# A change to a kernel

A Trainium2 kernel in Tile for eight cores. Each change is traced through the code before it is run; then its result is given, and at the end why.

## The inputs

From the reference program:

~~~python
D_MODEL = 1024
BATCH = 1
SEQ = 512
DEPTH = 1
GRID_W = 64
NA_HEADS = 8
NA_HEAD_DIM = 64
NA_WIN_H_MAX = 8
NA_WIN_W = 16
NA_WIDTH = NA_HEADS * NA_HEAD_DIM
MLA_HEADS = 8
MLA_Q_RANK = 384
MLA_KV_RANK = 256
MLA_NOPE_DIM = 64
MLA_ROPE_DIM = 32
MLA_V_DIM = 64
MLA_WIDTH = MLA_HEADS * MLA_V_DIM
ROPE_BASE = 10000.0
Q_BLOCK = 128
MIX_WIDTH = NA_WIDTH + MLA_WIDTH
IN_PROJ_WIDTH = 3 * NA_WIDTH + MLA_Q_RANK + MLA_KV_RANK + MLA_ROPE_DIM
PEER_HEADS = 8
PEER_N_KEYS = 128
PEER_N_EXPERTS = PEER_N_KEYS * PEER_N_KEYS
PEER_KEY_DIM = 256
PEER_TOPK = 16
PEER_CHUNK = 128
PLE_DIM = 256
DN_ALPHA = float((2 * DEPTH) ** 0.25)
DN_BETA = float((8 * DEPTH) ** -0.25)
LN_EPS = 1e-5
kernel_name = "hybrid_na_mla_peer_deepnorm_block"
_drawn_inputs = setup_float32
def setup_float32(seed: int = 0) -> dict:
    key = jax.random.key(0)
    ks = jax.random.split(key, 24)
    f32 = jnp.float32
    nrm = lambda k, shape, sc: jax.random.normal(k, shape, f32) * sc
    D = D_MODEL
    qd = MLA_NOPE_DIM + MLA_ROPE_DIM
    return {
        "x": nrm(ks[0], (BATCH, SEQ, D), 1.0),
        "p": nrm(ks[1], (DEPTH, BATCH, SEQ, PLE_DIM), 1.0),
        "emb_ln_g": 1.0 + nrm(ks[2], (D,), 0.02),
        "emb_ln_b": nrm(ks[3], (D,), 0.02),
        "w_in": nrm(ks[4], (DEPTH, D, IN_PROJ_WIDTH), D ** -0.5),
        "mla_q_norm_g": 1.0 + nrm(ks[5], (DEPTH, MLA_Q_RANK), 0.02),
        "mla_kv_norm_g": 1.0 + nrm(ks[6], (DEPTH, MLA_KV_RANK), 0.02),
        "w_uq": nrm(ks[7], (DEPTH, MLA_Q_RANK, MLA_HEADS * qd), MLA_Q_RANK ** -0.5),
        "w_ukv": nrm(ks[8], (DEPTH, MLA_KV_RANK, MLA_HEADS * (MLA_NOPE_DIM + MLA_V_DIM)), MLA_KV_RANK ** -0.5),
        "na_rpb": nrm(ks[9], (DEPTH, NA_HEADS, 2 * NA_WIN_H_MAX - 1, 2 * NA_WIN_W - 1), 0.5),
        "w_o": nrm(ks[10], (DEPTH, MIX_WIDTH, D), MIX_WIDTH ** -0.5 * DN_BETA),
        "ln1_g": 1.0 + nrm(ks[11], (DEPTH, D), 0.02),
        "ln1_b": nrm(ks[12], (DEPTH, D), 0.02),
        "peer_w_q": nrm(ks[13], (DEPTH, D, PEER_HEADS * PEER_KEY_DIM), D ** -0.5),
        "peer_sub_keys": nrm(ks[14], (DEPTH, 2, PEER_N_KEYS, PEER_KEY_DIM // 2), (PEER_KEY_DIM // 2) ** -0.5),
        "peer_u": nrm(ks[15], (DEPTH, PEER_N_EXPERTS, D), D ** -0.5),
        "peer_v": nrm(ks[16], (DEPTH, PEER_N_EXPERTS, D), DN_BETA * PEER_HEADS ** -0.5),
        "ple_w": nrm(ks[17], (DEPTH, PLE_DIM, D), PLE_DIM ** -0.5 * DN_BETA),
        "ple_gate_w": nrm(ks[18], (DEPTH, D, D), D ** -0.5),
        "ple_gate_b": nrm(ks[19], (DEPTH, D), 0.02),
        "ln2_g": 1.0 + nrm(ks[20], (DEPTH, D), 0.02),
        "ln2_b": nrm(ks[21], (DEPTH, D), 0.02),
    }
def setup_float32(seed=0):
    import zlib
    import numpy as np
    out = dict(_drawn_inputs(seed))
    spreads = {}
    factors = {'mla_q_norm_g': 8.0,
     'mla_kv_norm_g': 8.0,
     'ple_gate_b': 28.182,
     'ln2_g': 8.746,
     'ln2_b': 8.128,
     'na_rpb': 4.672}
    for name, (base, spread) in spreads.items():
        noise = np.random.default_rng([zlib.crc32(name.encode()), seed]).standard_normal(out[name].shape)
        drawn = base * np.exp(spread * noise) if base else spread * noise
        out[name] = __import__('jax').numpy.asarray(drawn.astype(out[name].dtype))
    for name, factor in factors.items():
        out[name] = (out[name] * factor).astype(out[name].dtype)
    return out
def setup_inputs():
    return {k: jnp.asarray(v).astype(jnp.bfloat16) for k, v in setup_float32(0).items()}
~~~

## The kernel

This version passes the check below.

~~~python
import ml_dtypes
import numpy as np
import concourse.bass as bass
import concourse.tile as tile
from concourse import mybir
from concourse.kernels.custom_comms.mesh import tile_mesh_allgather_device, tile_mesh_alltoall_device
BF = mybir.dt.bfloat16
HF = mybir.dt.float16
F32 = mybir.dt.float32
I32 = mybir.dt.int32
AF = mybir.ActivationFunctionType
ALU = mybir.AluOpType
AX = mybir.AxisListType
GROUPS = [list(range(8))]
ALL = ("core_a", "core_b", "hbm")
ALPHA = float(2 ** 0.25)
EPS = 1e-5
NEG = -1.0e30
AG = "R P F -> S P R F"
def input_shard_spec():
    return {
        "x": (None, ALL, None),
        "p": (None, None, ALL, None),
        "na_rpb": (None, ALL, None, None),
        "w_uq": (None, None, ALL),
        "w_ukv": (None, None, ALL),
        "peer_w_q": (None, None, ALL),
        "peer_u": (None, ALL, None),
        "peer_v": (None, ALL, None),
    }
def _rope_tables():
    t = np.arange(512)
    row = (t // 64).astype(np.float32)
    col = (t % 64).astype(np.float32)
    inv = (10000.0 ** (-np.arange(0, 16, 2, dtype=np.float32) / 16)).astype(np.float32)
    ang = np.concatenate([row[:, None] * inv[None], col[:, None] * inv[None]], axis=-1)
    return np.cos(ang).astype(np.float32), np.sin(ang).astype(np.float32)
def _consts():
    cos, sin = _rope_tables()
    cexp = np.repeat(cos, 2, axis=1)
    sexp = np.repeat(sin, 2, axis=1)
    sexp[:, 0::2] *= -1.0
    scale = 96.0 ** -0.5
    cs = np.concatenate([np.full((64, 512), scale, np.float32), cexp.T * scale, sexp.T * scale], axis=0)
    krt = np.concatenate([cexp, sexp], axis=1)
    z = np.zeros((31, 128), np.float32)
    for j in range(31):
        z[j, 78 - j] = 1.0
    q = np.arange(64)
    start = np.clip(q - 8, 0, 48)
    k = np.arange(64)
    ok = (k[None] >= start[:, None]) & (k[None] < start[:, None] + 16)
    mask = np.where(ok, 0.0, NEG).astype(np.float32)
    code = []
    for i in range(16):
        n = 16 if i == 0 else 8 if i == 1 else 5 if i < 4 else 3 if i < 8 else 1
        code += [i * 16 + j for j in range(n)]
    sel = np.zeros((8, 128, 64), np.float32)
    for c in range(8):
        sel[c, (c % 2) * 64 + np.arange(64), np.arange(64)] = 1.0
    return dict(
        sel=sel.reshape(1024, 64).astype(ml_dtypes.bfloat16),
        ident=np.eye(128, dtype=np.float32).astype(ml_dtypes.bfloat16),
        cs=np.ascontiguousarray(cs.astype(np.float32)),
        krt=np.ascontiguousarray(krt.astype(np.float32)),
        z=z.astype(ml_dtypes.bfloat16),
        mask=mask,
        code=np.broadcast_to(np.array(code, np.float32), (128, 54)).copy(),
    )
def kernel(tc, ins, outs):
    nc = tc.nc
    C = {k: nc.inline_tensor(v, name="cst_" + k) for k, v in _consts().items()}
    V, S, T, P, D = nc.vector, nc.scalar, nc.tensor, nc.gpsimd, nc.sync
    PS = bass.MemoryType.PSUM
    def allgather(out, in_):
        tile_mesh_allgather_device(tc, out, in_, AG, replica_groups=GROUPS)
    def alltoall(out, in_):
        tile_mesh_alltoall_device(tc, out, in_, replica_groups=GROUPS)
    PE, DVE, ACT, SP = (mybir.EngineType.PE, mybir.EngineType.DVE, mybir.EngineType.Activation, mybir.EngineType.SP)
    with tc.manual_schedule(engines={PE, DVE, ACT, SP}):
        _body(tc, nc, ins, outs, C, V, S, T, P, D, PS, allgather, alltoall)
def _body(tc, nc, ins, outs, C, V, S, T, P, D, PS, allgather, alltoall):
    pers = tc.alloc_tile_pool(name="pers", bufs=1)
    rA = tc.alloc_tile_pool(name="rA", bufs=1)
    rB = tc.alloc_tile_pool(name="rB", bufs=1)
    rU = tc.alloc_tile_pool(name="rU", bufs=1)
    rC = tc.alloc_tile_pool(name="rC", bufs=1)
    ps = tc.alloc_tile_pool(name="ps", bufs=2, space=PS)
    xo = pers.tile([64, 1024], BF, name="xo")
    D.dma_start(out=xo[:], in_=ins["x"][0, :, :])
    ident = pers.tile([128, 128], BF, name="ident")
    rpb = pers.tile([15, 31], BF, name="rpb")
    D.dma_start(out=rpb[:], in_=ins["na_rpb"][0, 0, :, :])
    zt = rC.tile([31, 128], BF, name="zt")
    D.dma_start(out=zt[:], in_=C["z"][:])
    mask = rC.tile([64, 64], F32, name="mask")
    prow = pers.tile([16, 128], BF, name="prow")
    prow2 = pers.tile([21, 128], BF, name="prow2")
    def load_rows(eng, dst, key, r0, n):
        src = ins[key]
        src = src[:] if len(src.shape) == 1 else src[0, :]
        eng.dma_start(out=dst[r0:r0 + n, :], in_=src.rearrange("(k p) -> k p", p=128))
    load_rows(S, prow, "emb_ln_g", 0, 8)
    S.dma_start(out=ident[:], in_=C["ident"][:])
    load_rows(S, prow, "emb_ln_b", 8, 8)
    mhalf = pers.tile([64, 1], F32, name="mhalf")
    V.memset(mhalf[:], -0.5)
    warm = pers.tile([64, 1], F32, name="warm")
    S.activation(warm[:], mhalf[:], AF.Square)
    for key, r0, n in (("ln1_g", 0, 8), ("ln1_b", 8, 8), ("mla_q_norm_g", 16, 3), ("mla_kv_norm_g", 19, 2)):
        load_rows(S, prow2, key, r0, n)
    wB = rC.tile([128, 8, 672], BF, name="wB")
    for g in range(2):
        D.dma_start(out=wB[:, 4 * g:4 * g + 4, :],
                    in_=ins["w_in"][0, 512 * g:512 * g + 512, 1536:2208].rearrange("(k p) c -> p k c", p=128))
    D.dma_start(out=mask[:], in_=C["mask"][:])
    pid = nc.sync.partition_id()
    wA = rC.tile([128, 8, 192], BF, name="wA")
    def load_wa(j):
        D.dma_start(out=wA[:, :, 64 * j:64 * j + 64],
                    in_=ins["w_in"][0].rearrange("(k p) c -> p k c", p=128)[:, :, bass.ds(pid * 64 + 512 * j, 64)])
    load_wa(0)
    load_wa(1)
    krt = pers.tile([64, 64], F32, name="krt")
    D.dma_start(out=krt[:], in_=C["krt"][bass.ds(pid * 64, 64), :])
    sel = pers.tile([128, 64], BF, name="sel")
    D.dma_start(out=sel[:], in_=C["sel"][bass.ds(pid * 128, 128), :])
    ones = pers.tile([1, 64], BF, name="ones")
    P.memset(ones[:], 1.0)
    kmask = pers.tile([128, 2], I32, name="kmask")
    P.memset(kmask[:, 0:1], -128)
    P.memset(kmask[:, 1:2], -256)
    kidx = pers.tile([128, 128], I32, name="kidx")
    P.iota(kidx[:], pattern=[[1, 128]], base=0, channel_multiplier=0)
    io16 = pers.tile([128, 16, 64], BF, name="io16")
    P.iota(io16[:], pattern=[[1, 16], [0, 64]], base=0, channel_multiplier=0, allow_small_or_imprecise_dtypes=True)
    io2 = pers.tile([128, 128, 2], BF, name="io2")
    P.iota(io2[:], pattern=[[1, 128], [0, 2]], base=0, channel_multiplier=0, allow_small_or_imprecise_dtypes=True)
    identh = pers.tile([128, 128], HF, name="identh")
    V.tensor_copy(identh[:], ident[:])
    def ln_stats(src, st, i):
        V.bn_stats(out=st[:, i, :], in_=src[:, 512 * i:512 * i + 512])
    def ln_apply(src, st, nm, dt):
        mv = pers.tile([64, 2], F32, name=nm + "mv")
        V.bn_aggr(out=mv[:], in_=st[:])
        rs = pers.tile([64, 1], F32, name=nm + "rs")
        V.tensor_scalar(out=rs[:], in0=mv[:, 1:2], scalar1=EPS, scalar2=None, op0=ALU.add)
        P.tensor_tensor(out=rs[:], in0=rs[:], in1=mhalf[:], op=ALU.pow)
        y = pers.tile([64, 1024], dt, name=nm + "y", tag="ly" if nm != "l1" else "l1y")
        V.tensor_scalar(out=y[:], in0=src[:], scalar1=mv[:, 0:1], scalar2=rs[:, 0:1], op0=ALU.subtract, op1=ALU.mult)
        return y
    def affine_rows(y, g, b, nm):
        o = pers.tile([64, 1024], F32, name=nm)
        P.tensor_tensor(out=o[:], in0=y[:], in1=g[:], op=ALU.mult)
        P.tensor_tensor(out=o[:], in0=o[:], in1=b[:], op=ALU.add)
        return o
    def transpose_rows(y, gcol, bcol, nm, dt):
        o = pers.tile([128, 8, 64], dt, name=nm)
        for h, (k0, k1) in enumerate(((0, 5), (5, 8))):
            pt = ps.tile([128, k1 - k0, 64], dt, name="tp")
            for k in range(k0, k1):
                T.transpose(pt[:, k - k0, :], y[:, 128 * k:128 * k + 128], (ident if dt == BF else identh)[0:64, 0:64])
            if h == 0:
                t1 = pers.tile([128, 5, 64], F32, name="t1")
                V.tensor_tensor(out=t1[:], in0=pt[:], in1=gT[:, gcol:gcol + 5].unsqueeze(2).to_broadcast([128, 5, 64]), op=ALU.mult)
                V.tensor_tensor(out=o[:, 0:5, :], in0=t1[:], in1=gT[:, bcol:bcol + 5].unsqueeze(2).to_broadcast([128, 5, 64]), op=ALU.add)
            else:
                for k in range(k0, k1):
                    S.activation(o[:, k, :], pt[:, k - k0, :], AF.Identity, scale=gT[:, gcol + k:gcol + k + 1],
                                 bias=gT[:, bcol + k:bcol + k + 1])
        return o
    est = pers.tile([64, 2, 6], F32, name="est")
    rps = ps.tile([31, 15], BF, name="tp")
    T.transpose(rps[:], rpb[:], ident[0:15, 0:15])
    rpbT = rC.tile([31, 15], BF, name="rpbT")
    ln_stats(xo, est, 0)
    V.tensor_copy(rpbT[:], rps[:])
    ln_stats(xo, est, 1)
    gT = pers.tile([128, 37], F32, name="gT")
    tbp = []
    def tbmm(hb):
        tps = ps.tile([64, 32, 16], F32, name="ut")
        tbp.append(tps)
        for kc in range(32 * hb, 32 * hb + 32):
            T.matmul(tps[:, kc - 32 * hb, 0:15], lhsT=zt[:, 63 - kc:127 - kc], rhs=rpbT[:], start=True, stop=True)
    tbmm(0)
    gps = ps.tile([128, 16], BF, name="tp")
    T.transpose(gps[:], prow[:], ident[0:16, 0:16])
    S.copy(gT[:, 0:16], gps[:])
    y0 = ln_apply(xo, est, "e", HF)
    hTo = transpose_rows(y0, 0, 8, "hTo", HF)
    tbmm(1)
    hTa = rC.tile([128, 8, 8, 64], HF, name="hTa")
    allgather(hTa[:].rearrange("p r k t -> p r (k t)"), hTo[:].rearrange("p k t -> p (k t)"))
    zk = ps.tile([64, 288], F32, name="mm")
    zq = ps.tile([64, 384], F32, name="mm")
    for k in range(8):
        T.matmul(zk[:], lhsT=hTo[:, k, :], rhs=wB[:, k, 384:672], start=(k == 0), stop=(k == 7))
    for k in range(8):
        T.matmul(zq[:], lhsT=hTo[:, k, :], rhs=wB[:, k, 0:384], start=(k == 0), stop=(k == 7))
    wuqb = rC.tile([128, 3, 96], BF, name="wuqb")
    wukvb = rC.tile([128, 2, 128], BF, name="wukvb")
    wuq = rC.tile([128, 3, 128], HF, name="wuq")
    wukv = rC.tile([128, 2, 128], HF, name="wukv")
    cs = rC.tile([128, 512], F32, name="cs")
    wo = rC.tile([128, 8, 1024], BF, name="wo")
    def load_wo(hp, q):
        D.dma_start(out=wo[64 * hp:64 * hp + 64, 4 * q:4 * q + 4, :],
                    in_=ins["w_o"][0, 512 * hp + 256 * q:512 * hp + 256 * q + 256, :].rearrange("(r p) d -> p r d", p=64))
    V.memset(wA[0:1, 0, 128:129], 0.0)
    TB = rC.tile([128, 1024], BF, name="TB")
    for hb in range(2):
        V.tensor_tensor(
            out=TB[0:64, 0:960].rearrange("p (d k) -> p d k", k=64)[:, :, 32 * hb:32 * hb + 32],
            in0=tbp[hb][:, :, 0:15].rearrange("p k d -> p d k"),
            in1=mask[:, 32 * hb:32 * hb + 32].unsqueeze(1).to_broadcast([64, 15, 32]), op=ALU.add)
    load_wa(2)
    D.dma_start(out=wuqb[:], in_=ins["w_uq"][0].rearrange("(k p) c -> p k c", p=128))
    D.dma_start(out=wukvb[:], in_=ins["w_ukv"][0].rearrange("(k p) c -> p k c", p=128))
    D.dma_start(out=cs[:], in_=C["cs"][:])
    crow = rC.tile([64, 768], HF, name="crow")
    P.memset(crow[:, 640:704], 0.0)
    sq = rC.tile([64, 384], F32, name="sq")
    ss = pers.tile([64, 2], F32, name="ss")
    S.activation(sq[:, 0:256], zk[:, 0:256], AF.Square, accum_out=ss[:, 1:2])
    S.activation(sq[:], zq[:], AF.Square, accum_out=ss[:, 0:1])
    rr = pers.tile([64, 2], F32, name="rr")
    krc = rC.tile([64, 32], F32, name="krc")
    krs = rC.tile([64, 32], F32, name="krs")
    kr2 = zk[:, 256:288].rearrange("p (i two) -> p i two", two=2)
    ks2 = krs[:].rearrange("p (i two) -> p i two", two=2)
    sn2 = krt[:, 32:64].rearrange("p (i two) -> p i two", two=2)
    V.tensor_tensor(out=krc[:], in0=zk[:, 256:288], in1=krt[:, 0:32], op=ALU.mult)
    V.tensor_tensor(out=ks2[:, :, 0], in0=kr2[:, :, 1], in1=sn2[:, :, 0], op=ALU.mult)
    V.tensor_tensor(out=ks2[:, :, 1], in0=kr2[:, :, 0], in1=sn2[:, :, 1], op=ALU.mult)
    V.tensor_scalar(out=rr[:, 1:2], in0=ss[:, 1:2], scalar1=1.0 / 256, scalar2=EPS, op0=ALU.mult, op1=ALU.add)
    V.tensor_tensor(out=crow[:, 704:768].rearrange("p (a c) -> p a c", a=2), in0=krc[:].unsqueeze(1).to_broadcast([64, 2, 32]),
                    in1=krs[:].unsqueeze(1).to_broadcast([64, 2, 32]), op=ALU.add)
    V.tensor_scalar(out=rr[:, 0:1], in0=ss[:, 0:1], scalar1=1.0 / 384, scalar2=EPS, op0=ALU.mult, op1=ALU.add)
    P.tensor_tensor(out=rr[:], in0=rr[:], in1=mhalf[:].to_broadcast([64, 2]), op=ALU.pow)
    V.tensor_scalar(out=crow[:, 384:640], in0=zk[:, 0:256], scalar1=rr[:, 1:2], scalar2=None, op0=ALU.mult)
    S.mul(crow[:, 0:384], zq[:], rr[:, 0:1])
    qk = ps.tile([128, 512], F32, name="sc")
    for k in range(8):
        T.matmul(qk[:], lhsT=wA[:, k, 0:128], rhs=hTa[:, :, k, :], start=(k == 0), stop=(k == 7))
    ctp = ps.tile([128, 6, 64], HF, name="tp")
    for k in (3, 4, 5, 0, 1, 2):
        T.transpose(ctp[:, k, :], crow[:, 128 * k:128 * k + 128], identh[0:64, 0:64])
    cTo = rC.tile([128, 6, 64], HF, name="cTo")
    V.tensor_copy(cTo[:], ctp[:])
    QT = [rC.tile([64, 512], HF, name="QTn"), rC.tile([128, 512], HF, name="QTm")]
    KT = [rC.tile([64, 512], HF, name="KTn"), rC.tile([128, 512], HF, name="KTm")]
    vT = rC.tile([128, 512], BF, name="vT")
    Vr = rC.tile([128, 2, 4, 64], BF, name="Vr")
    S.mul(QT[0][:], qk[0:64, :], 0.125)
    V.tensor_copy(KT[0][:], qk[64:128, :])
    cTa = rC.tile([128, 8, 6, 64], HF, name="cTa")
    allgather(cTa[:].rearrange("p r k t -> p r (k t)"), cTo[:].rearrange("p k t -> p (k t)"))
    gps2 = ps.tile([128, 21], BF, name="tp")
    T.transpose(gps2[:], prow2[:], ident[0:21, 0:21])
    S.copy(gT[:, 16:37], gps2[:])
    S.copy(TB[64:128, 64:1024], TB[0:64, 0:960])
    for k in range(3):
        V.tensor_scalar(out=wuq[:, k, 0:96], in0=wuqb[:, k, :], scalar1=gT[:, 32 + k:33 + k], scalar2=None, op0=ALU.mult)
    for k in range(2):
        V.tensor_scalar(out=wukv[:, k, :], in0=wukvb[:, k, :], scalar1=gT[:, 35 + k:36 + k], scalar2=None, op0=ALU.mult)
    sw = wuq[:, :, 96:128].rearrange("p k (i two) -> p k i two", two=2)
    so = wuq[:, :, 64:96].rearrange("p k (i two) -> p k i two", two=2)
    V.tensor_copy(sw[:, :, :, 0], so[:, :, :, 1])
    V.tensor_copy(sw[:, :, :, 1], so[:, :, :, 0])
    V.memset(wo[0:1, 0, 0:1], 0.0)
    load_wo(0, 0)
    load_wo(0, 1)
    load_wo(1, 0)
    load_wo(1, 1)
    bc = {}
    def load_bc(key):
        bc[key] = pers.tile([64, 1024], BF, name="bc_" + key, tag="bc_" + key.replace("emb_ln", "ln2"))
        src = ins[key]
        src = src[:].unsqueeze(0) if len(src.shape) == 1 else src[0:1, :]
        D.dma_start(out=bc[key][:], in_=src.to_broadcast([64, 1024]))
    load_bc("emb_ln_g")
    load_bc("emb_ln_b")
    uT = rB.tile([128, 8, 2048], BF, name="uT", offset=0)
    uview = ins["peer_u"][0].rearrange("(e p) d -> p e d", p=128)
    un = []
    def load_u(g):
        ut = rA.tile([128, 2, 1024], BF, name="un%d" % g, offset=4096 * g)
        D.dma_start(out=ut[:], in_=uview[:, 2 * g:2 * g + 2, :])
        un.append(ut)
    skr = pers.tile([128, 2, 128], BF, name="skr")
    D.dma_start(out=skr[:], in_=ins["peer_sub_keys"][0].rearrange("a k d -> k a d"))
    po = pers.tile([64, 256], BF, name="po")
    D.dma_start(out=po[:], in_=ins["p"][0, 0, :, :])
    gb = pers.tile([1, 1024], BF, name="gb")
    D.dma_start(out=gb[:], in_=ins["ple_gate_b"][0:1, :])
    codef = pers.tile([128, 54], F32, name="codef")
    D.dma_start(out=codef[:], in_=C["code"][:])
    wq = pers.tile([128, 8, 256], BF, name="wq")
    D.dma_start(out=wq[:], in_=ins["peer_w_q"][0].rearrange("(k p) c -> p k c", p=128))
    for g in range(3):
        load_u(g)
    sums = rC.tile([128, 2, 4], F32, name="sums")
    negm = rC.tile([128, 2, 4], F32, name="negm")
    arow = rC.tile([128, 4, 128], BF, name="arow")
    ov = {}
    prt = {}
    ptt = {}
    def score(n):
        hd, i = divmod(n, 4)
        sp = ps.tile([128, 512], F32, name="sc")
        T.matmul(sp[:], lhsT=QT[hd][:, 128 * i:128 * i + 128], rhs=KT[hd][:], start=True, stop=(hd == 1))
        if hd == 0:
            T.matmul(sp[:], lhsT=ident[:], rhs=TB[:, 64 * (7 - 2 * i):64 * (7 - 2 * i) + 512], start=False, stop=True)
        V.tensor_reduce(out=negm[:, hd, i:i + 1], in_=sp[:], axis=AX.X, op=ALU.max, negate=True)
        prt[n] = rC.tile([128, 512], BF, name="pr", bufs=3)
        S.activation(prt[n][:], sp[:], AF.Exp, bias=negm[:, hd, i:i + 1], accum_out=sums[:, hd, i:i + 1])
    def trans(n):
        tp = ps.tile([128, 4, 128], BF, name="tp")
        for kt in range(4):
            T.transpose(tp[:, kt, :], prt[n][:, 128 * kt:128 * kt + 128], ident[:])
        ptt[n] = rC.tile([128, 4, 128], BF, name="PT", bufs=3)
        if n in (1, 4, 6):
            S.copy(ptt[n][:], tp[:])
        else:
            V.tensor_copy(ptt[n][:], tp[:])
    def vrows(hd):
        vp = ps.tile([128, 4, 64], BF, name="tp")
        for kt in range(4):
            T.transpose(vp[:, kt, :], vT[64 * hd:64 * hd + 64, 128 * kt:128 * kt + 128], ident[64 * hd:64 * hd + 64, 64 * hd:64 * hd + 64])
        S.copy(Vr[:, hd, :, :], vp[:])
    def pv(n):
        hd, i = divmod(n, 4)
        if i == 0:
            ov[hd] = ps.tile([128, 4, 64], F32, name="mm")
        for kt in range(4):
            T.matmul(ov[hd][:, i, :], lhsT=ptt[n][:, kt, :], rhs=Vr[:, hd, kt, :], start=(kt == 0), stop=(kt == 3))
        if i == 3:
            V.reciprocal(sums[:, hd, :], sums[:, hd, :])
            V.tensor_tensor(out=arow[:, :, 64 * hd:64 * hd + 64], in0=ov[hd][:],
                            in1=sums[:, hd, :].unsqueeze(2).to_broadcast([128, 4, 64]), op=ALU.mult)
    def mla_proj():
        qm = ps.tile([128, 512], F32, name="mm")
        for k in range(3):
            T.matmul(qm[:], lhsT=wuq[:, k, :], rhs=cTa[:, :, k, :], start=(k == 0), stop=(k == 2))
        km = ps.tile([128, 512], F32, name="ut")
        for k in range(2):
            T.matmul(km[:], lhsT=wukv[:, k, :], rhs=cTa[:, :, 3 + k, :], start=(k == 0), stop=(k == 1))
        V.tensor_copy(KT[1][64:128, :].rearrange("p (r t) -> p r t", r=8), cTa[64:128, :, 5, :])
        V.tensor_tensor(out=QT[1][:], in0=qm[:], in1=cs[:], op=ALU.mult)
        S.copy(KT[1][0:64, :], km[0:64, :])
        S.copy(vT[64:128, :], km[64:128, :])
    vn = ps.tile([64, 512], F32, name="mm")
    for k in range(8):
        T.matmul(vn[:], lhsT=wA[:, k, 128:192], rhs=hTa[:, :, k, :], start=(k == 0), stop=(k == 7))
    S.copy(vT[0:64, :], vn[:])
    score(0)
    score(1)
    vrows(0)
    for n in range(8):
        if n + 2 < 8:
            score(n + 2)
        if n == 1:
            mla_proj()
        trans(n)
        if n == 3:
            vrows(1)
        if n >= 1:
            pv(n - 1)
    pv(7)
    ap = ps.tile([128, 4, 128], BF, name="tp")
    for i in range(4):
        T.transpose(ap[:, i, :], arow[:, i, :], ident[:])
    aT = rC.tile([128, 512], BF, name="aT")
    V.tensor_copy(aT[:].rearrange("p (i t) -> p i t", i=4), ap[:])
    aR = rC.tile([128, 8, 64], BF, name="aR")
    alltoall(aR[:], aT[:].rearrange("p (s t) -> p s t", s=8))
    def utrans(e, eng):
        up = ps.tile([128, 8, 128], BF, name="ut")
        for k in range(8):
            T.transpose(up[:, k, :], un[e // 2][:, e % 2, 128 * k:128 * k + 128], ident[:])
        if eng == 0:
            V.tensor_copy(uT[:, :, 128 * e:128 * e + 128], up[:])
        else:
            S.copy(uT[:, :, 128 * e:128 * e + 128], up[:])
    skp = ps.tile([128, 2, 128], BF, name="tp")
    for a in range(2):
        T.transpose(skp[:, a, :], skr[:, a, :], ident[:])
    skT = pers.tile([128, 2, 128], BF, name="skT")
    S.copy(skT[:], skp[:])
    utrans(0, 0)
    plw = pers.tile([128, 2, 1024], BF, name="plw")
    V.memset(plw[0:1, 0, 0:1], 0.0)
    D.dma_start(out=plw[:], in_=ins["ple_w"][0].rearrange("(k p) c -> p k c", p=128))
    gw = rU.tile([128, 8, 1024], BF, name="gw", offset=0)
    for g in range(4):
        D.dma_start(out=gw[:, 2 * g:2 * g + 2, :],
                    in_=ins["ple_gate_w"][0, 256 * g:256 * g + 256, :].rearrange("(k p) c -> p k c", p=128))
    ppp = ps.tile([128, 2, 64], BF, name="tp")
    for a in range(2):
        T.transpose(ppp[:, a, :], po[:, 128 * a:128 * a + 128], ident[0:64, 0:64])
    pT = pers.tile([128, 2, 64], BF, name="pT")
    V.tensor_scalar(out=pT[:], in0=ppp[:], scalar1=0.5, scalar2=None, op0=ALU.mult)
    for e in range(1, 3):
        utrans(e, e % 2)
    h0 = affine_rows(y0, bc["emb_ln_g"], bc["emb_ln_b"], "hrow")
    r1 = pers.tile([64, 1024], F32, name="r1")
    lst = pers.tile([64, 2, 6], F32, name="lst")
    for n in range(2):
        mx = ps.tile([64, 512], F32, name="mm")
        for r in range(8):
            T.matmul(mx[:], lhsT=aR[:, r, :], rhs=wo[:, r, 512 * n:512 * n + 512], start=(r == 0), stop=(r == 7))
        V.scalar_tensor_tensor(out=r1[:, 512 * n:512 * n + 512], in0=h0[:, 512 * n:512 * n + 512], scalar=ALPHA,
                               in1=mx[:], op0=ALU.mult, op1=ALU.add)
        ln_stats(r1, lst, n)
    for e in range(3, 6):
        utrans(e, 1)
    y1 = ln_apply(r1, lst, "l1", BF)
    h1To = transpose_rows(y1, 16, 24, "h1To", BF)
    h1Ta = pers.tile([128, 8, 8, 64], BF, name="h1Ta")
    allgather(h1Ta[:].rearrange("p r k t -> p r (k t)"), h1To[:].rearrange("p k t -> p (k t)"))
    codei = pers.tile([128, 54], I32, name="codei")
    V.tensor_copy(codei[:], codef[:])
    gp = ps.tile([128, 8, 64], F32, name="tp")
    pp = ps.tile([128, 8, 64], F32, name="tp")
    def gate(d):
        for k in range(8):
            T.matmul(gp[:, d, :], lhsT=gw[:, k, 128 * d:128 * d + 128], rhs=h1To[:, k, :], start=(k == 0), stop=False)
        T.matmul(gp[:, d, :], lhsT=gb[:, 128 * d:128 * d + 128], rhs=ones[:], start=False, stop=True)
        for k in range(2):
            T.matmul(pp[:, d, :], lhsT=plw[:, k, 128 * d:128 * d + 128], rhs=pT[:, k, :], start=(k == 0), stop=(k == 1))
    un3 = rA.tile([128, 2, 1024], BF, name="un3", offset=4096 * 3)
    V.memset(un3[0:1, 0, 0:1], 0.0)
    D.dma_start(out=un3[:], in_=uview[:, 6:8, :])
    un.append(un3)
    for g in range(4, 8):
        load_u(g)
    for d in range(5):
        gate(d)
    qT = pers.tile([128, 2, 512], BF, name="qT")
    Sm = pers.tile([128, 4, 2, 128], F32, name="Sm")
    for a in range(2):
        qp = ps.tile([128, 512], F32, name="mm")
        for k in range(8):
            T.matmul(qp[:], lhsT=wq[:, k, 128 * a:128 * a + 128], rhs=h1Ta[:, :, k, :], start=(k == 0), stop=(k == 7))
        S.copy(qT[:, a, :], qp[:])
        gate(5 + a)
    gate(7)
    th = pers.tile([128, 8, 64], F32, name="th", tag="r1")
    r2 = pers.tile([128, 8, 64], F32, name="r2")
    S.activation(th[:], gp[:], AF.Tanh, scale=0.5)
    for b in range(2):
        sp = ps.tile([128, 2, 2, 128], F32, name="mm")
        for i in range(2):
            for a in range(2):
                T.matmul(sp[:, i, a, :], lhsT=qT[:, a, 256 * b + 128 * i:256 * b + 128 * i + 128], rhs=skT[:, a, :], start=True, stop=True)
        V.scalar_tensor_tensor(out=Sm[:, 2 * b:2 * b + 2].rearrange("p s a k -> p (s a) k").bitcast(I32),
                               in0=sp[:].rearrange("p s a k -> p (s a) k").bitcast(I32), scalar=kmask[:, 0:1],
                               in1=kidx[:].unsqueeze(1).to_broadcast([128, 4, 128]), op0=ALU.bitwise_and, op1=ALU.bitwise_or)
    rC.release()
    rD = tc.alloc_tile_pool(name="rD", bufs=1)
    vts = []
    for g in range(8):
        vg = rA.tile([128, 2, 1024], BF, name="vt%d" % g, offset=4096 * g)
        if g == 0:
            V.memset(vg[0:1, 0, 0:1], 0.0)
        D.dma_start(out=vg[:], in_=ins["peer_v"][0].rearrange("(e p) d -> p e d", p=128)[:, 2 * g:2 * g + 2, :])
        vts.append(vg)
    for key in ("ln2_g", "ln2_b"):
        load_bc(key)
    def vw(e, d):
        return vts[e // 2][:, e % 2, 128 * d:128 * d + 128]
    Hs = rD.tile([128, 16, 512], BF, name="Hs")
    def ustream():
        for e in range(16):
            hp = ps.tile([128, 512], F32, name=("sc", "mm")[e % 2])
            if 1 <= e < 11:
                utrans(5 + e, 1)
            for k in range(8):
                T.matmul(hp[:], lhsT=uT[:, k, 128 * e:128 * e + 128], rhs=h1Ta[:, :, k, :], start=(k == 0), stop=(k == 7))
                if k == 7:
                    S.activation(Hs[:, e, :], hp[:], AF.Gelu)
                yield
    us = ustream()
    def umm(n):
        for _ in range(n):
            next(us, None)
    umm(32)
    V1 = rD.tile([128, 4, 2, 16], F32, name="V1")
    for s in range(4):
        for a in range(2):
            V.max(out=V1[:, s, a, 0:8], in_=Sm[:, s, a, :])
        for a in range(2):
            V.match_replace(out=Sm[:, s, a, :], in_to_replace=V1[:, s, a, 0:8], in_values=Sm[:, s, a, :], imm_value=NEG)
        for a in range(2):
            V.max(out=V1[:, s, a, 8:16], in_=Sm[:, s, a, :])
    cand = rD.tile([128, 4, 54], F32, name="cand")
    off = 0
    for i0, ni, nj in ((0, 1, 16), (1, 1, 8), (2, 2, 5), (4, 4, 3), (8, 8, 1)):
        V.tensor_tensor(out=cand[:, :, off:off + ni * nj].rearrange("p s (i j) -> p s i j", j=nj),
                        in0=V1[:, :, 0, i0:i0 + ni].unsqueeze(3).to_broadcast([128, 4, ni, nj]),
                        in1=V1[:, :, 1, 0:nj].unsqueeze(2).to_broadcast([128, 4, ni, nj]), op=ALU.add)
        off += ni * nj
    V.scalar_tensor_tensor(out=cand[:].bitcast(I32), in0=cand[:].bitcast(I32), scalar=kmask[:, 1:2],
                           in1=codei[:].unsqueeze(1).to_broadcast([128, 4, 54]), op0=ALU.bitwise_and, op1=ALU.bitwise_or)
    CV = rD.tile([128, 4, 16], F32, name="CV")
    for s in range(4):
        V.max(out=CV[:, s, 0:8], in_=cand[:, s, :])
    for s in range(4):
        V.match_replace(out=cand[:, s, :], in_to_replace=CV[:, s, 0:8], in_values=cand[:, s, :], imm_value=NEG)
    for s in range(4):
        V.max(out=CV[:, s, 8:16], in_=cand[:, s, :])
    EG = rD.tile([128, 4, 2, 3, 16], BF, name="EG")
    ex = rD.tile([128, 4, 16], F32, name="ex")
    V.tensor_tensor(out=ex[:], in0=CV[:], in1=CV[:, :, 0:1].to_broadcast([128, 4, 16]), op=ALU.subtract)
    S.activation(ex[:], ex[:], AF.Exp)
    umm(18)
    V.scalar_tensor_tensor(out=th[:], in0=th[:], scalar=1.0, in1=pp[:], op0=ALU.add, op1=ALU.mult)
    V.scalar_tensor_tensor(out=r2[:], in0=h1To[:], scalar=ALPHA, in1=th[:], op0=ALU.mult, op1=ALU.add)
    ki = rD.tile([128, 128], I32, name="ki")
    V.tensor_scalar(out=ki[:], in0=V1[:].rearrange("p s a i -> p (s a i)").bitcast(I32), scalar1=127, scalar2=None, op0=ALU.bitwise_and)
    kb = rD.tile([128, 4, 2, 16], BF, name="kb")
    V.tensor_copy(kb[:].rearrange("p s a i -> p (s a i)"), ki[:])
    ab = rD.tile([128, 2, 64], I32, name="ab")
    cvi = CV[:].rearrange("p s k -> p (s k)").bitcast(I32)
    V.tensor_scalar(out=ab[:, 0, :], in0=cvi, scalar1=4, scalar2=15, op0=ALU.logical_shift_right, op1=ALU.bitwise_and)
    V.tensor_scalar(out=ab[:, 1, :], in0=cvi, scalar1=15, scalar2=None, op0=ALU.bitwise_and)
    abb = rD.tile([128, 2, 64], BF, name="abb")
    V.tensor_copy(abb[:], ab[:])
    es = rD.tile([128, 4], F32, name="es")
    for a in range(2):
        oh = rD.tile([128, 16, 64], BF, name="oh")
        V.tensor_tensor(out=oh[:], in0=abb[:, a, :].unsqueeze(1).to_broadcast([128, 16, 64]), in1=io16[:], op=ALU.is_equal)
        V.tensor_tensor(out=oh[:].rearrange("p i (s k) -> p s i k", s=4), in0=oh[:].rearrange("p i (s k) -> p s i k", s=4),
                        in1=kb[:, :, a, :].unsqueeze(3).to_broadcast([128, 4, 16, 16]), op=ALU.mult)
        for w in (8, 4, 2):
            V.tensor_tensor(out=oh[:, 0:w, :], in0=oh[:, 0:w, :], in1=oh[:, w:2 * w, :], op=ALU.add)
        V.tensor_tensor(out=EG[:, :, :, a, :], in0=oh[:, 0, :].rearrange("p (s k) -> p s k", s=4).unsqueeze(2).to_broadcast([128, 4, 2, 16]),
                        in1=oh[:, 1, :].rearrange("p (s k) -> p s k", s=4).unsqueeze(2).to_broadcast([128, 4, 2, 16]), op=ALU.add)
        if a == 0:
            V.tensor_reduce(out=es[:], in_=ex[:], axis=AX.X, op=ALU.add)
            V.reciprocal(es[:], es[:])
            for u in range(2):
                V.tensor_tensor(out=EG[:, :, u, 2, :], in0=ex[:], in1=es[:].unsqueeze(2).to_broadcast([128, 4, 16]), op=ALU.mult)
    er = rD.tile([128, 8, 48], BF, name="er")
    alltoall(er[:], EG[:].rearrange("p s u a r -> p (s u) (a r)"))
    erc = rD.tile([128, 3, 8, 16], BF, name="erc")
    V.tensor_copy(erc[:], er[:].rearrange("p h (a r) -> p a h r", a=3))
    umm(14)
    ep = ps.tile([128, 3, 64], F32, name="tp")
    for a in range(3):
        T.matmul(ep[:, a, :], lhsT=erc[:, a, :, :].rearrange("p h r -> p (h r)"), rhs=sel[:], start=True, stop=True)
    eT = rD.tile([128, 3, 64], BF, name="eT")
    V.tensor_copy(eT[:], ep[:])
    TA = 40
    TB2 = 64 - TA
    gsp = [rD.tile([128, 128, TA], BF, name="gsa"), rD.tile([128, 128, TB2], BF, name="gsb")]
    grp = [rU.tile([128, 8, 16, TA], BF, name="gra", offset=0), rU.tile([128, 8, 16, TB2], BF, name="grb", offset=256 * TA)]
    def gsend(h):
        alltoall(grp[h][:].rearrange("p r e t -> p r (e t)"), gsp[h][:].rearrange("p (s e) t -> p s (e t)", s=8))
    for ch in range(8):
        E1 = rD.tile([128, 4, 128, 2], BF, name="E1", bufs=3)
        E2 = rD.tile([128, 4, 128, 2], BF, name="E2", bufs=3)
        def tok(a):
            return eT[:, a, 8 * ch:8 * ch + 8].rearrange("p (c t) -> p c t", t=2).unsqueeze(2).to_broadcast([128, 4, 128, 2])
        iob = io2[:].unsqueeze(1).to_broadcast([128, 4, 128, 2])
        V.tensor_tensor(out=E2[:], in0=iob, in1=tok(1), op=ALU.is_equal)
        V.tensor_tensor(out=E1[:], in0=iob, in1=tok(0), op=ALU.is_equal)
        (P if ch in (2, 5) else V).tensor_tensor(out=E2[:], in0=E2[:], in1=tok(2), op=ALU.mult)
        umm(5)
        for b in range(2):
            gp = ps.tile([128, 4, 128], F32, name="ut")
            for t in range(4):
                tt = 4 * b + t
                T.matmul(gp[:, t, :], lhsT=E2[:, tt // 2, :, tt % 2], rhs=E1[:, tt // 2, :, tt % 2], start=True, stop=True)
            h, t0 = (0, 8 * ch + 4 * b) if ch < TA // 8 else (1, 8 * ch + 4 * b - TA)
            S.copy(gsp[h][:, :, t0:t0 + 4].rearrange("p e t -> p t e"), gp[:])
        if ch in (TA // 8 - 1, 7):
            gsend(ch // 7)
    umm(200)
    for h, (t0, n) in enumerate(((0, TA), (TA, TB2))):
        for e in range(16):
            hv = Hs[:, e, :].rearrange("p (r t) -> p r t", r=8)[:, :, t0:t0 + n]
            V.tensor_tensor(out=hv, in0=hv, in1=grp[h][:, :, e, :], op=ALU.mult)
    def hs(e, t0, n):
        return Hs[:, e, :].rearrange("p (r t) -> p r t", r=8)[:, :, t0:t0 + n]
    def exch(nm, n, off):
        a = rB.tile([128, 8, 4, n], BF, name="ys" + nm, offset=off)
        b = rB.tile([128, 8, 4, n], BF, name="yv" + nm, offset=off + 64 * n)
        return a, b
    def send(y):
        alltoall(y[1][:].rearrange("p r d t -> p r (d t)"), y[0][:].rearrange("p r d t -> p r (d t)"))
    ya = [exch("a0", TA, 0), exch("a1", TA, 128 * TA)]
    yb = [exch("b0", TB2, 256 * TA), exch("b1", TB2, 256 * TA + 128 * TB2)]
    yp = [ps.tile([128, 8, TA], F32, name=nm) for nm in ("sc", "sc", "ut", "ut")]
    for e in range(16):
        for d in range(4):
            T.matmul(yp[d][:], lhsT=vw(e, d), rhs=hs(e, 0, TA), start=(e == 0), stop=(e == 15))
    for d in range(4):
        (V.tensor_copy if d % 2 == 0 else S.copy)(ya[0][0][:, :, d, :], yp[d][:])
    send(ya[0])
    for d in range(4):
        yq = ps.tile([128, 8, TA], F32, name="mm")
        for e in range(16):
            T.matmul(yq[:], lhsT=vw(e, 4 + d), rhs=hs(e, 0, TA), start=(e == 0), stop=(e == 15))
        (V.tensor_copy if d % 2 == 0 else S.copy)(ya[1][0][:, :, d, :], yq[:])
    send(ya[1])
    def part_b(h, between=None):
        for d in range(4):
            if d % 2 == 0:
                yq = ps.tile([128, 2, 8, TB2], F32, name="sc")
            for e in range(16):
                T.matmul(yq[:, d % 2, :, :], lhsT=vw(e, 4 * h + d), rhs=hs(e, TA, TB2), start=(e == 0), stop=(e == 15))
            if d == 1 and between is not None:
                between()
            if d % 2 == 1:
                S.copy(yb[h][0][:, :, d - 1:d + 1, :], yq[:].rearrange("p d r t -> p r d t"))
    def sums4(y, h, t0, n):
        red = rD.tile([128, 28 * n], HF, name="red", tag="gsa")
        def part(w, o):
            return red[:, o * 4 * n:(o + w) * 4 * n].rearrange("p (r d t) -> p r d t", r=w, d=4)
        t4, t2, t1 = part(4, 0), part(2, 4), part(1, 6)
        V.tensor_tensor(out=t4, in0=y[:, 0:4], in1=y[:, 4:8], op=ALU.add)
        V.tensor_tensor(out=t2, in0=t4[:, 0:2], in1=t4[:, 2:4], op=ALU.add)
        V.tensor_tensor(out=t1, in0=t2[:, 0:1], in1=t2[:, 1:2], op=ALU.add)
        t = rD.tile([128, 4, n], HF, name="ts%d" % n, bufs=2)
        V.tensor_tensor(out=t[:], in0=t1[:, 0], in1=r2[:, 4 * h:4 * h + 4, t0:t0 + n], op=ALU.add)
        return t
    def rows(t, n, tag):
        fp = ps.tile([n, 4, 128], F32, name=tag)
        for d in range(4):
            T.matmul(fp[:, d, :], lhsT=t[:, d, :], rhs=identh[:], start=True, stop=True)
        return fp
    def ln2_stat(fp, st, h):
        V.bn_stats(out=st[:, h, :], in_=fp[:].rearrange("p d c -> p (d c)"))
    def ln2(fps, st, n, nm):
        mv = pers.tile([n, 2], F32, name="mv" + nm)
        V.bn_aggr(out=mv[:], in_=st[:])
        rs = pers.tile([n, 1], F32, name="rs" + nm)
        V.tensor_scalar(out=rs[:], in0=mv[:, 1:2], scalar1=EPS, scalar2=None, op0=ALU.add)
        P.tensor_tensor(out=rs[:], in0=rs[:], in1=mhalf[0:n, :], op=ALU.pow)
        c = rB.tile([n, 1024], F32, name="c" + nm, offset=(20480 if nm == "a" else 24576))
        y = pers.tile([n, 1024], BF, name="y" + nm, tag="ly" if nm == "a" else "l1y")
        for h in range(2):
            V.scalar_tensor_tensor(out=c[:, 512 * h:512 * h + 512], in0=fps[h][:].rearrange("p d c -> p (d c)"), scalar=mv[:, 0:1],
                                   in1=bc["ln2_g"][0:n, 512 * h:512 * h + 512], op0=ALU.subtract, op1=ALU.mult)
        V.scalar_tensor_tensor(out=y[:], in0=c[:], scalar=rs[:, 0:1], in1=bc["ln2_b"][0:n, :], op0=ALU.mult, op1=ALU.add)
        return y
    orow = outs[0][0].rearrange("(r t) d -> t r d", r=8)
    sta = pers.tile([TA, 2, 6], F32, name="sta")
    stb = pers.tile([TB2, 2, 6], F32, name="stb")
    ta0 = sums4(ya[0][1], 0, 0, TA)
    fa = []
    def first_rows():
        fa.append(rows(ta0, TA, "tp"))
        ln2_stat(fa[0], sta, 0)
    part_b(0, first_rows)
    send(yb[0])
    ta1 = sums4(ya[1][1], 1, 0, TA)
    fa.append(rows(ta1, TA, "tp"))
    ln2_stat(fa[1], sta, 1)
    part_b(1)
    oy = ln2(fa, sta, TA, "a")
    fina = rU.tile([TA, 8, 1024], BF, name="fina", offset=0)
    allgather(fina[:], oy[:])
    D.dma_start(out=orow[0:TA], in_=fina[:])
    send(yb[1])
    tb0 = sums4(yb[0][1], 0, TA, TB2)
    fb = [rows(tb0, TB2, "ut")]
    ln2_stat(fb[0], stb, 0)
    tb1 = sums4(yb[1][1], 1, TA, TB2)
    fb.append(rows(tb1, TB2, "ut"))
    ln2_stat(fb[1], stb, 1)
    oz = ln2(fb, stb, TB2, "b")
    finb = rD.tile([TB2, 8, 1024], BF, name="finb", tag="Hs")
    allgather(finb[:], oz[:])
    D.dma_start(out=orow[TA:64], in_=finb[:])
    ps.release()
    rD.release()
    rU.release()
    rB.release()
    rA.release()
    pers.release()
~~~

## The check

Each version is built for the chip and then run in the instruction-level simulator with its race detector on. The run must end, and the outputs must be finite and agree with the reference within bounds. A version can fail by a data race, a semaphore race, a deadlock, NaN or inf, wrong values, a read of memory that it has not written, or a refusal by the build. The simulator fills memory that was never written with NaN and refuses most reads of bytes that still belong to an earlier tile. Tile gives a tile its slot at its first write; tiles of one tag take their slots in the order in which the code first writes them, while other ready work may be reordered; a deadlock over slots is found when the kernel is built. The race detector takes semaphore waits and drains, with what follows from them, as order. Queue order serves between TensorE's matmuls and transposes, except in the row-tile case below; on another engine it does not order a compute instruction's write after an earlier compute instruction's read, whatever the distance. It also counts as data races, when nothing orders them, two engines on one PSUM bank and 32-partition quadrant, reads included; two matmuls from different row tiles of one tiling mode into one bank and quadrant; and two Pool instructions in which different Q7 cores both read or both write the same 16 partitions, the cores being counted from each operand's start partition. A wait on an engine's compute instruction covers its earlier compute instructions. Most reads of SBUF or PSUM bytes last written under another tensor's name are refused, padding included.

## Change 1, to the kernel above

~~~diff
--- before.py
+++ after.py
@@ -466,8 +466,14 @@
             V.memset(vg[0:1, 0, 0:1], 0.0)
         D.dma_start(out=vg[:], in_=ins["peer_v"][0].rearrange("(e p) d -> p e d", p=128)[:, 2 * g:2 * g + 2, :])
         vts.append(vg)
+    bs = []
     for key in ("ln2_g", "ln2_b"):
         load_bc(key)
+        bt = rD.tile([56, 512], BF, name="bs_" + key)
+        P.memset(bt[:], 0.0)
+        for h in range(2):
+            D.dma_start(out=bt[32 * h:32 * h + 24, :], in_=ins[key][0:1, 512 * h:512 * h + 512].to_broadcast([24, 512]))
+        bs.append(bt)
     def vw(e, d):
         return vts[e // 2][:, e % 2, 128 * d:128 * d + 128]
     Hs = rD.tile([128, 16, 512], BF, name="Hs")
@@ -584,14 +590,14 @@
             V.tensor_tensor(out=hv, in0=hv, in1=grp[h][:, :, e, :], op=ALU.mult)
     def hs(e, t0, n):
         return Hs[:, e, :].rearrange("p (r t) -> p r t", r=8)[:, :, t0:t0 + n]
-    def exch(nm, n, off):
-        a = rB.tile([128, 8, 4, n], BF, name="ys" + nm, offset=off)
-        b = rB.tile([128, 8, 4, n], BF, name="yv" + nm, offset=off + 64 * n)
+    def exch(nm, nd, n, off):
+        a = rB.tile([128, 8, nd, n], BF, name="ys" + nm, offset=off)
+        b = rB.tile([128, 8, nd, n], BF, name="yv" + nm, offset=off + 16 * nd * n)
         return a, b
     def send(y):
         alltoall(y[1][:].rearrange("p r d t -> p r (d t)"), y[0][:].rearrange("p r d t -> p r (d t)"))
-    ya = [exch("a0", TA, 0), exch("a1", TA, 128 * TA)]
-    yb = [exch("b0", TB2, 256 * TA), exch("b1", TB2, 256 * TA + 128 * TB2)]
+    ya = [exch("a0", 4, TA, 0), exch("a1", 4, TA, 128 * TA)]
+    yb = [exch("b0", 6, TB2, 256 * TA), exch("b1", 2, TB2, 256 * TA + 192 * TB2)]
     yp = [ps.tile([128, 8, TA], F32, name=nm) for nm in ("sc", "sc", "ut", "ut")]
     for e in range(16):
         for d in range(4):
@@ -605,26 +611,25 @@
             T.matmul(yq[:], lhsT=vw(e, 4 + d), rhs=hs(e, 0, TA), start=(e == 0), stop=(e == 15))
         (V.tensor_copy if d % 2 == 0 else S.copy)(ya[1][0][:, :, d, :], yq[:])
     send(ya[1])
-    def part_b(h, between=None):
-        for d in range(4):
-            if d % 2 == 0:
-                yq = ps.tile([128, 2, 8, TB2], F32, name="sc")
+    def part_b(d0):
+        yq = ps.tile([128, 2, 8, TB2], F32, name="sc")
+        for d in range(2):
             for e in range(16):
-                T.matmul(yq[:, d % 2, :, :], lhsT=vw(e, 4 * h + d), rhs=hs(e, TA, TB2), start=(e == 0), stop=(e == 15))
-            if d == 1 and between is not None:
-                between()
-            if d % 2 == 1:
-                S.copy(yb[h][0][:, :, d - 1:d + 1, :], yq[:].rearrange("p d r t -> p r d t"))
-    def sums4(y, h, t0, n):
-        red = rD.tile([128, 28 * n], HF, name="red", tag="gsa")
+                T.matmul(yq[:, d, :, :], lhsT=vw(e, d0 + d), rhs=hs(e, TA, TB2), start=(e == 0), stop=(e == 15))
+        dst = yb[1][0][:] if d0 == 6 else yb[0][0][:, :, d0:d0 + 2, :]
+        S.copy(dst, yq[:].rearrange("p d r t -> p r d t"))
+    def sums(y, d0, nd, t0, n, t):
+        red = rD.tile([128, 7 * nd * n], HF, name="red", tag="gsa")
         def part(w, o):
-            return red[:, o * 4 * n:(o + w) * 4 * n].rearrange("p (r d t) -> p r d t", r=w, d=4)
+            return red[:, o * nd * n:(o + w) * nd * n].rearrange("p (r d t) -> p r d t", r=w, d=nd)
         t4, t2, t1 = part(4, 0), part(2, 4), part(1, 6)
         V.tensor_tensor(out=t4, in0=y[:, 0:4], in1=y[:, 4:8], op=ALU.add)
         V.tensor_tensor(out=t2, in0=t4[:, 0:2], in1=t4[:, 2:4], op=ALU.add)
         V.tensor_tensor(out=t1, in0=t2[:, 0:1], in1=t2[:, 1:2], op=ALU.add)
+        V.tensor_tensor(out=t, in0=t1[:, 0], in1=r2[:, d0:d0 + nd, t0:t0 + n], op=ALU.add)
+    def sums4(y, h, t0, n):
         t = rD.tile([128, 4, n], HF, name="ts%d" % n, bufs=2)
-        V.tensor_tensor(out=t[:], in0=t1[:, 0], in1=r2[:, 4 * h:4 * h + 4, t0:t0 + n], op=ALU.add)
+        sums(y, 4 * h, 4, t0, n, t[:])
         return t
     def rows(t, n, tag):
         fp = ps.tile([n, 4, 128], F32, name=tag)
@@ -648,33 +653,57 @@
         return y
     orow = outs[0][0].rearrange("(r t) d -> t r d", r=8)
     sta = pers.tile([TA, 2, 6], F32, name="sta")
-    stb = pers.tile([TB2, 2, 6], F32, name="stb")
+    tsb0 = rD.tile([128, 6, 32], HF, name="tsb0")
+    tsb1 = rD.tile([128, 2, TB2], HF, name="tsb1")
+    P.memset(tsb0[:], 0.0)
+    stb = pers.tile([56, 3, 6], F32, name="stb")
+    P.memset(stb[:], 1.0)
     ta0 = sums4(ya[0][1], 0, 0, TA)
-    fa = []
-    def first_rows():
-        fa.append(rows(ta0, TA, "tp"))
-        ln2_stat(fa[0], sta, 0)
-    part_b(0, first_rows)
-    send(yb[0])
+    part_b(0)
+    fa = [rows(ta0, TA, "tp")]
+    ln2_stat(fa[0], sta, 0)
+    part_b(2)
     ta1 = sums4(ya[1][1], 1, 0, TA)
     fa.append(rows(ta1, TA, "tp"))
     ln2_stat(fa[1], sta, 1)
-    part_b(1)
+    part_b(4)
+    send(yb[0])
     oy = ln2(fa, sta, TA, "a")
+    part_b(6)
     fina = rU.tile([TA, 8, 1024], BF, name="fina", offset=0)
     allgather(fina[:], oy[:])
     D.dma_start(out=orow[0:TA], in_=fina[:])
     send(yb[1])
-    tb0 = sums4(yb[0][1], 0, TA, TB2)
-    fb = [rows(tb0, TB2, "ut")]
-    ln2_stat(fb[0], stb, 0)
-    tb1 = sums4(yb[1][1], 1, TA, TB2)
-    fb.append(rows(tb1, TB2, "ut"))
-    ln2_stat(fb[1], stb, 1)
-    oz = ln2(fb, stb, TB2, "b")
-    finb = rD.tile([TB2, 8, 1024], BF, name="finb", tag="Hs")
+    fb = ps.tile([56, 4, 128], F32, name="ut")
+    sums(yb[0][1], 0, 6, TA, TB2, tsb0[:, :, 0:TB2])
+    for d in range(4):
+        T.matmul(fb[0:32, d, :], lhsT=tsb0[:, d, :], rhs=identh[:], start=True, stop=True)
+    for d in range(2):
+        T.matmul(fb[32:32 + TB2, d, :], lhsT=tsb0[:, 4 + d, 0:TB2], rhs=identh[:], start=True, stop=True)
+    B0, B1 = slice(0, TB2), slice(32, 32 + TB2)
+    V.bn_stats(out=stb[B0, 0, :], in_=fb[B0].rearrange("p d c -> p (d c)"))
+    V.bn_stats(out=stb[B1, 1, :], in_=fb[B1, 0:2].rearrange("p d c -> p (d c)"))
+    V.tensor_copy(stb[B1, 0, :], stb[B0, 0, :])
+    V.tensor_copy(stb[B0, 1, :], stb[B1, 1, :])
+    sums(yb[1][1], 6, 2, TA, TB2, tsb1[:])
+    for d in range(2):
+        T.matmul(fb[32:32 + TB2, 2 + d, :], lhsT=tsb1[:, d, :], rhs=identh[:], start=True, stop=True)
+    V.bn_stats(out=stb[B1, 2, :], in_=fb[B1, 2:4].rearrange("p d c -> p (d c)"))
+    V.tensor_copy(stb[B0, 2, :], stb[B1, 2, :])
+    mvb = pers.tile([56, 2], F32, name="mvb")
+    V.bn_aggr(out=mvb[:], in_=stb[:])
+    rsb = pers.tile([56, 1], F32, name="rsb")
+    V.tensor_scalar(out=rsb[:], in0=mvb[:, 1:2], scalar1=EPS, scalar2=None, op0=ALU.add)
+    P.tensor_tensor(out=rsb[:], in0=rsb[:], in1=mhalf[0:56, :], op=ALU.pow)
+    cb = rB.tile([56, 512], F32, name="cb", offset=24576)
+    oz = pers.tile([56, 512], BF, name="oz", tag="l1y")
+    V.scalar_tensor_tensor(out=cb[:], in0=fb[:].rearrange("p d c -> p (d c)"), scalar=mvb[:, 0:1], in1=bs[0][:],
+                           op0=ALU.subtract, op1=ALU.mult)
+    V.scalar_tensor_tensor(out=oz[:], in0=cb[:], scalar=rsb[:, 0:1], in1=bs[1][:], op0=ALU.mult, op1=ALU.add)
+    finb = rD.tile([56, 8, 512], BF, name="finb", tag="Hs")
     allgather(finb[:], oz[:])
-    D.dma_start(out=orow[TA:64], in_=finb[:])
+    D.dma_start(out=orow[TA:64, :, 0:512], in_=finb[B0])
+    S.dma_start(out=orow[TA:64, :, 512:1024], in_=finb[B1])
     ps.release()
     rD.release()
     rU.release()
~~~

### Trace

1. Hunks in order.
 - Loader: after each `load_bc`, a new rD tile `bs_*` [56,512] BF, Pool memset, two 24-row DMAs on SP.
 - `exch` takes `nd`; `yb` becomes 6+2 column blocks instead of 4+4.
 - `part_b(d0)` does two blocks per call with one "sc" tile; the callback is gone.
 - `sums` is factored out of `sums4`.
 - Tail A: `tsb0`, `tsb1` in rD, `stb` [56,3,6]; four `part_b` calls with rows/statistics between them; `send(yb[0])` after the third.
 - Tail B: one PSUM tile `fb` [56,4,128] tag "ut", statistics copied between partition halves, `cb`, `oz` [56,512], `finb` [56,8,512], two output DMAs.

2. Offsets in rB, TA=40, TB2=24. ya0: 8·4·40·2 = 2560 B, and 16·4·40 = 2560, so 0–5120; ya1 5120–10240. yb0: 8·6·24·2 = 2304 each, 10240–12544 and 12544–14848. yb1 starts at 10240+192·24 = 14848, 768 each, ending at 16384. `ca` takes 20480–24576; `cb` takes 24576–26624. All lie inside uT's 32768 with no overlap.

3. SBUF space. rD loses the two "ts24" slots (384 B) and gains 2048 + 384 + 96 B. A rough sum gives about 56 KB for rD, 56 KB for pers and 80 KiB for rA, rB and rU, near 194,000 bytes against roughly 208 KiB (212,992). `finb` needs 8192 B in the 16384 B "Hs" slot. With `rD` in the place of the released `rC`, space is ample.

4. Does `def sums` break the tile `sums` used in `score` and `pv`? Both are closures over the same local name. Their last call is `pv(7)`, well before the `def`, so they saw the tile. Python's late binding does no harm here.

5. `bs` bytes. `P.memset(bt[:], 0.0)` covers 56 rows; the DMAs write rows 0–23 (columns 0–511) and 32–55 (columns 512–1023). Both overlap the memset, so Tile orders them by the write-after-write dependency. Rows 24–31 remain zero. Could SP wait on Pool while Pool waits on SP? The memset needs only rC bytes released by earlier work; nothing before it in the code depends on these DMAs.

6. `part_b`, first, middle and last. d0=0 fills yb0 blocks 0–1, d0=2 blocks 2–3, d0=4 blocks 4–5, d0=6 all of yb1. Every byte of `ysb0` is written before `send(yb[0])`, and `ysb1` before `send(yb[1])`. "sc" is 2·8·24·4 = 1536 B, one bank, two slots; third and fourth calls wait for `S.copy` of the first and second, which depend only on their own matmuls. TensorE's interleaved `rows` waits on ya data already sent. No cycle appears. Collective order stays ya0, ya1, yb0, fina, yb1, finb on every core.

7. `sums` with nd=6, n=24: `red` has 1008 elements; parts occupy 0–576, 576–864, 864–1008. The last add writes `tsb0[:, :, 0:24]` from `r2[:, 0:6, 40:64]`, shape [128,6,24] on all three. For nd=2: 336 elements, `r2[:, 6:8, 40:64]`. With nd=4 it is the old arithmetic. The tag "gsa" is first written in the same sequence as formerly.

8. `fb` coverage. Four matmuls with M=32 write rows 0–31 of all 512 columns; rows 24–31 come from the Pool-zeroed pad of `tsb0`, so they are zeros. Two with M=24 write rows 32–55, columns 0–255; later two write columns 256–511. Thus all 56×512 are written before the final read. Output start 32 with M=24 is a legal column tile: the Trainium skill's TensorE page puts the column tile at the output's start partition, 0/32/64/96. K=128 throughout, so there is no second row tile.

9. Does a later `start=True` destroy earlier columns? The Trainium skill's PSUM page says the flag clears bits over the bank and written quadrants, not data. Each matmul is its own complete group, so nothing later accumulates there.

10. Bank conflict: `V.bn_stats(... fb[B1, 0:2])` reads quadrant 1 of the bank that TensorE later writes at `fb[32:56, 2+d]`. The later matmul needs `tsb1`, written by VectorE `sums(yb[1][1], ...)` after that `bn_stats`. VectorE is scheduled manually in code order, and a wait on its instruction covers the earlier ones. That closes the write side; the following `bn_stats` and the full read of `fb` depend on matmul data.

11. Column mapping: rows 0–23 hold blocks 0–3; rows 32–55 hold 4+d, then 6 and 7 at 2+d, i.e. columns 512–1023. This matches `bs` and the two output slices `orow[40:64, :, 0:512]` and `512:1024`, which are disjoint in DRAM.

12. Statistics. Row j gets segment 0 (512 values) directly, segments 1 and 2 (256 each) by copy from row 32+j, and the reverse for upper rows; all three slots are filled on 0–23 and 32–55. Rows 24–31 keep Pool's 1.0, so counts are nonzero and variance is finite; the final pad is 0·rs+0. The segments are unequal, so is the mean right? The six numbers per chunk must carry counts and `bn_aggr` must weight by them. The Trainium skill does not say; fill 1.0 instead of 0 is consistent with counts. An unweighted aggregate would give wrong values. This stays an open dependency, not a shown fault.

13. Operand legality. The copies between starts 0 and 32 have one input each, and the skill's VectorE page makes a start-quadrant change a hold, not a fault. The closing `scalar_tensor_tensor` takes one PSUM input and SBUF inputs all starting at partition 0, so the different-quadrant hang is not met. Pool instructions all start at partition 0, so Q7 cores keep their own partitions, and none touches PSUM.

14. Gather: `oz` is fully written on 56 rows before `allgather`, pad included; its "l1y" predecessor `y1` was read by transposes long before. `finb` takes "Hs" after `part_b(6)`. The collective's body is not printed; 24 and 40 rows already appear.

15. Weighing: no certain failure is found. The riskiest new access is TensorE's write of `fb[32:56, 2:4]` beside VectorE's read of that bank, closed by `lhsT=tsb1[:, d, :]`; the remaining doubt is weighting of unequal segments. The forecast is a pass.

Verdict before the run: it passes the check (chance of passing: 80 in 100).

### Result

The version passed the check.

## Why change 1 passed

A near version produced NaN or inf:

~~~text
concourse.bass_interp.WorkerFailure: Worker process crashed during simulation: 1 (exit code 1), 2 (exit code 1), 3 (exit code 1), 4 (exit code 1), 5 (exit code 1), 6 (exit code 1), 8 (exit code 1)
Worker 1 raised bass_rust.NonfiniteError: mvb_1811 has 8 nan elements, 14.285714285714285%
(The other workers' errors are in this exception's `raised`, and on stderr.)
~~~

From that version to this one:

~~~diff
--- before.py
+++ after.py
@@ -658,5 +658,5 @@
     P.memset(tsb0[:], 0.0)
     stb = pers.tile([56, 3, 6], F32, name="stb")
-    P.memset(stb[:], 0.0)
+    P.memset(stb[:], 1.0)
     ta0 = sums4(ya[0][1], 0, 0, TA)
     part_b(0)
~~~

The tightest place is the eight pad partitions 24–31 of `stb`. The split layout puts 24 tokens on partitions 0–23 and again on 32–55, and every statistics write goes to `B0` or `B1`, so nothing but the Pool memset ever writes `stb` on 24–31. `V.bn_aggr(out=mvb[:], in_=stb[:])` nevertheless aggregates all 56 partitions.

In the near version the memset value was 0.0. Its message says `mvb_1811 has 8 nan elements`, 14.2857 % of the tile: `mvb` is [56,2], 112 elements, so 8 is 7.14 % and 16 would be 14.29 %. The percentage fits 8 of 56, one column of the tile. Eight is exactly the number of pad partitions. Likely the zeros act as zero counts and the aggregation divides zero by zero; which of the six fields are counts is not printed.

`P.memset(stb[:], 1.0)` is the only differing line, and it makes the pad rows finite. Their values are never output: `orow` takes `finb[B0]` and `finb[B1]` only. The deciding rule, that a zero-filled statistics row aggregates to NaN, comes from the message together with the one differing line. The matching zero fill of `tsb0` keeps the pad of `fb` written and finite.

On a chip. No chip run of this version is shown, and a pass in the simulator leaves that open.

The trace in hindsight. Step 12 decided it: it named pad rows 24–31 and tied the 1.0 fill to nonzero counts, which the near version's NaN supports. Its open doubt, unequal 512/256/256 segments, is settled in the simulator by the values agreeing.

Step 6's collective order, "ya0, ya1, yb0, fina, yb1, finb", holds in the code although the `part_b` calls moved. Step 3's "two "ts24" slots (384 B)" is 2·4·24·2 = 384, correct.

Step 14 rested on the collective's body, left out; step 3's total was rough.

To carry over. When a statistics tile is widened to span a partition gap, check what the gap rows hold before `bn_aggr` reads them: here a zero fill gave NaN and a fill of 1.0 stayed finite.
